# Differential-attention scores computed two heads at a time, with the PSUM bank table and the ACT/DVE step order rearranged to fit

A Trainium2 kernel in raw Bass, reviewed for correctness before it was run.

## The reference

~~~python
import math
import jax, jax.numpy as jnp
from jax import lax
import numpy as np
D_MODEL = 1024
BATCH = 1
SEQ = 256
DEPTH = 2
MLA_HEADS = 8
MLA_Q_LORA = 512
MLA_KV_LORA = 256
MLA_NOPE = 128
MLA_ROPE = 64
MLA_V = 128
ROPE_THETA = 10000.0
DIFF_HEADS = 8
DIFF_HEAD_DIM = 64
D_FF_DENSE = 2816
N_EXPERTS = 8
TOP_K = 2
D_FF_EXPERT = 3584
Q_BLOCK = 128
EPS = 1e-6
N_DENSE = (DEPTH + 1) // 2
N_MOE = DEPTH // 2
W_CQ = MLA_Q_LORA
W_CKV = MLA_KV_LORA
W_KR = MLA_ROPE
W_DQ = DIFF_HEADS * 2 * DIFF_HEAD_DIM
W_DK = DIFF_HEADS * 2 * DIFF_HEAD_DIM
W_DV = DIFF_HEADS * 2 * DIFF_HEAD_DIM
D_IN = W_CQ + W_CKV + W_KR + W_DQ + W_DK + W_DV
MLA_OUT = MLA_HEADS * MLA_V
DIFF_OUT = DIFF_HEADS * 2 * DIFF_HEAD_DIM
kernel_name = "hybrid_mla_diffattn_gated_moe_encoder"
def rms_norm(x, gain):
    xf = x.astype(jnp.float32)
    y = xf * lax.rsqrt(jnp.mean(xf * xf, axis=-1, keepdims=True) + EPS)
    return (y * gain.astype(jnp.float32)).astype(x.dtype)
def apply_rope(x, pos):
    half = x.shape[-1] // 2
    inv_freq = ROPE_THETA ** (-jnp.arange(half, dtype=jnp.float32) / half)
    ang = pos.astype(jnp.float32)[..., None] * inv_freq
    ang = ang.reshape(ang.shape[:2] + (1,) * (x.ndim - 3) + (half,))
    cos, sin = jnp.cos(ang), jnp.sin(ang)
    xf = x.astype(jnp.float32)
    x1, x2 = xf[..., :half], xf[..., half:]
    return jnp.concatenate([x1 * cos - x2 * sin, x2 * cos + x1 * sin], axis=-1).astype(x.dtype)
def alibi_slopes():
    return 2.0 ** (-8.0 * jnp.arange(1, DIFF_HEADS + 1, dtype=jnp.float32) / DIFF_HEADS)
def to_blocks(a):
    b, s = a.shape[:2]
    a = a.reshape((b, s // Q_BLOCK, Q_BLOCK) + a.shape[2:])
    return jnp.moveaxis(a, 1, 0)
def from_blocks(a):
    a = jnp.moveaxis(a, 0, 1)
    return a.reshape((a.shape[0], a.shape[1] * a.shape[2]) + a.shape[3:])
def mla_attention(c_q, c_kv, k_rope, pos, q_norm_g, kv_norm_g, w_uq, w_ukv,
                  qn_nope_g, qn_rope_g, kn_nope_g, kn_rope_g):
    b, s, _ = c_q.shape
    q = (rms_norm(c_q, q_norm_g) @ w_uq).reshape(b, s, MLA_HEADS, MLA_NOPE + MLA_ROPE)
    kv = (rms_norm(c_kv, kv_norm_g) @ w_ukv).reshape(b, s, MLA_HEADS, MLA_NOPE + MLA_V)
    q_nope = rms_norm(q[..., :MLA_NOPE], qn_nope_g)
    q_rope = apply_rope(rms_norm(q[..., MLA_NOPE:], qn_rope_g), pos)
    k_nope = rms_norm(kv[..., :MLA_NOPE], kn_nope_g)
    v = kv[..., MLA_NOPE:]
    k_r = apply_rope(rms_norm(k_rope, kn_rope_g), pos)
    scale = (MLA_NOPE + MLA_ROPE) ** -0.5
    def block(args):
        qn, qr = args
        sc = (jnp.einsum('bqhn,bkhn->bhqk', qn, k_nope)
              + jnp.einsum('bqhr,bkr->bhqk', qr, k_r))
        p = jax.nn.softmax(sc.astype(jnp.float32) * scale, axis=-1).astype(v.dtype)
        return jnp.einsum('bhqk,bkhv->bqhv', p, v)
    o = from_blocks(lax.map(block, (to_blocks(q_nope), to_blocks(q_rope))))
    return o.reshape(b, s, MLA_OUT)
def diff_attention(q, k, v, pos, qn_g, kn_g, lam_q1, lam_k1, lam_q2, lam_k2,
                   subln_g, lambda_init):
    b, s, _ = q.shape
    q = rms_norm(q.reshape(b, s, DIFF_HEADS, 2, DIFF_HEAD_DIM), qn_g)
    k = rms_norm(k.reshape(b, s, DIFF_HEADS, 2, DIFF_HEAD_DIM), kn_g)
    v = v.reshape(b, s, DIFF_HEADS, 2 * DIFF_HEAD_DIM)
    lam = (jnp.exp(jnp.sum(lam_q1.astype(jnp.float32) * lam_k1.astype(jnp.float32)))
           - jnp.exp(jnp.sum(lam_q2.astype(jnp.float32) * lam_k2.astype(jnp.float32)))
           + lambda_init)
    slopes = alibi_slopes()
    pos_f = pos.astype(jnp.float32)
    scale = DIFF_HEAD_DIM ** -0.5
    def block(args):
        qb, pq = args
        sc = jnp.einsum('bqhcd,bkhcd->bhcqk', qb, k).astype(jnp.float32) * scale
        dist = jnp.abs(pq[:, :, None] - pos_f[:, None, :])
        sc = sc - slopes[None, :, None, None, None] * dist[:, None, None]
        p = jax.nn.softmax(sc, axis=-1)
        w = (p[:, :, 0] - lam * p[:, :, 1]).astype(v.dtype)
        return jnp.einsum('bhqk,bkhv->bqhv', w, v)
    o = from_blocks(lax.map(block, (to_blocks(q), to_blocks(pos_f))))
    o = rms_norm(o, subln_g) * (1.0 - lambda_init)
    return o.reshape(b, s, DIFF_OUT)
def swiglu(h, w_gate, w_up, w_down):
    return (jax.nn.silu(h @ w_gate) * (h @ w_up)) @ w_down
def moe_swiglu(h, w_router, w_gate_e, w_up_e, w_down_e):
    b, s, d = h.shape
    t = h.reshape(b * s, d)
    logits = (t @ w_router).astype(jnp.float32)
    top_vals, top_idx = lax.top_k(logits, TOP_K)
    top_w = jax.nn.softmax(top_vals, axis=-1)
    combine = jnp.sum(jax.nn.one_hot(top_idx, N_EXPERTS, dtype=jnp.float32)
                      * top_w[..., None], axis=1).astype(t.dtype)
    out = jnp.zeros_like(t)
    for e in range(N_EXPERTS):
        y = swiglu(t, w_gate_e[e], w_up_e[e], w_down_e[e])
        out = out + combine[:, e:e + 1] * y
    return out.reshape(b, s, d)
def setup_inputs(seed: int = 0) -> dict:
    key = jax.random.key(seed)
    keys = iter(jax.random.split(key, 64))
    def w(shape, fan_in):
        return jax.random.normal(next(keys), shape, jnp.float32) * (fan_in ** -0.5)
    def gain(shape):
        return 1.0 + 0.02 * jax.random.normal(next(keys), shape, jnp.float32)
    def small(shape, std):
        return std * jax.random.normal(next(keys), shape, jnp.float32)
    L = DEPTH
    return {
        "x": jax.random.normal(next(keys), (BATCH, SEQ, D_MODEL), jnp.float32),
        "positions": jnp.broadcast_to(jnp.arange(SEQ, dtype=jnp.int32), (BATCH, SEQ)),
        "attn_norm_g": gain((L, D_MODEL)),
        "w_in": w((L, D_MODEL, D_IN), D_MODEL),
        "w_gate": w((L, D_MODEL, 2 * D_MODEL), D_MODEL),
        "mla_q_norm_g": gain((L, MLA_Q_LORA)),
        "mla_kv_norm_g": gain((L, MLA_KV_LORA)),
        "mla_w_uq": w((L, MLA_Q_LORA, MLA_HEADS * (MLA_NOPE + MLA_ROPE)), MLA_Q_LORA),
        "mla_w_ukv": w((L, MLA_KV_LORA, MLA_HEADS * (MLA_NOPE + MLA_V)), MLA_KV_LORA),
        "mla_qn_nope_g": gain((L, MLA_NOPE)),
        "mla_qn_rope_g": gain((L, MLA_ROPE)),
        "mla_kn_nope_g": gain((L, MLA_NOPE)),
        "mla_kn_rope_g": gain((L, MLA_ROPE)),
        "diff_qn_g": gain((L, DIFF_HEAD_DIM)),
        "diff_kn_g": gain((L, DIFF_HEAD_DIM)),
        "diff_lam_q1": small((L, DIFF_HEAD_DIM), 0.1),
        "diff_lam_k1": small((L, DIFF_HEAD_DIM), 0.1),
        "diff_lam_q2": small((L, DIFF_HEAD_DIM), 0.1),
        "diff_lam_k2": small((L, DIFF_HEAD_DIM), 0.1),
        "diff_subln_g": gain((L, 2 * DIFF_HEAD_DIM)),
        "w_branch_a": w((L, MLA_OUT, D_MODEL), MLA_OUT),
        "w_branch_b": w((L, DIFF_OUT, D_MODEL), DIFF_OUT),
        "w_out": w((L, D_MODEL, D_MODEL), D_MODEL),
        "ffn_norm_g": gain((L, D_MODEL)),
        "dense_w_gate": w((N_DENSE, D_MODEL, D_FF_DENSE), D_MODEL),
        "dense_w_up": w((N_DENSE, D_MODEL, D_FF_DENSE), D_MODEL),
        "dense_w_down": w((N_DENSE, D_FF_DENSE, D_MODEL), D_FF_DENSE),
        "moe_w_router": w((N_MOE, D_MODEL, N_EXPERTS), D_MODEL),
        "moe_w_gate": w((N_MOE, N_EXPERTS, D_MODEL, D_FF_EXPERT), D_MODEL),
        "moe_w_up": w((N_MOE, N_EXPERTS, D_MODEL, D_FF_EXPERT), D_MODEL),
        "moe_w_down": w((N_MOE, N_EXPERTS, D_FF_EXPERT, D_MODEL), D_FF_EXPERT),
    }
def reference(x, positions, attn_norm_g, w_in, w_gate, mla_q_norm_g, mla_kv_norm_g,
              mla_w_uq, mla_w_ukv, mla_qn_nope_g, mla_qn_rope_g, mla_kn_nope_g,
              mla_kn_rope_g, diff_qn_g, diff_kn_g, diff_lam_q1, diff_lam_k1,
              diff_lam_q2, diff_lam_k2, diff_subln_g, w_branch_a, w_branch_b, w_out,
              ffn_norm_g, dense_w_gate, dense_w_up, dense_w_down, moe_w_router,
              moe_w_gate, moe_w_up, moe_w_down):
    splits = [W_CQ, W_CQ + W_CKV, W_CQ + W_CKV + W_KR, W_CQ + W_CKV + W_KR + W_DQ,
              W_CQ + W_CKV + W_KR + W_DQ + W_DK]
    for layer in range(DEPTH):
        h = rms_norm(x, attn_norm_g[layer])
        c_q, c_kv, k_rope, dq, dk, dv = jnp.split(h @ w_in[layer], splits, axis=-1)
        o_a = mla_attention(c_q, c_kv, k_rope, positions,
                            mla_q_norm_g[layer], mla_kv_norm_g[layer],
                            mla_w_uq[layer], mla_w_ukv[layer],
                            mla_qn_nope_g[layer], mla_qn_rope_g[layer],
                            mla_kn_nope_g[layer], mla_kn_rope_g[layer])
        lambda_init = 0.8 - 0.6 * math.exp(-0.3 * layer)
        o_b = diff_attention(dq, dk, dv, positions, diff_qn_g[layer], diff_kn_g[layer],
                             diff_lam_q1[layer], diff_lam_k1[layer],
                             diff_lam_q2[layer], diff_lam_k2[layer],
                             diff_subln_g[layer], lambda_init)
        g_a, g_b = jnp.split(jax.nn.sigmoid(h @ w_gate[layer]), 2, axis=-1)
        merged = g_a * (o_a @ w_branch_a[layer]) + g_b * (o_b @ w_branch_b[layer])
        x = x + merged @ w_out[layer]
        h = rms_norm(x, ffn_norm_g[layer])
        j = layer // 2
        if layer % 2 == 0:
            x = x + swiglu(h, dense_w_gate[j], dense_w_up[j], dense_w_down[j])
        else:
            x = x + moe_swiglu(h, moe_w_router[j], moe_w_gate[j], moe_w_up[j], moe_w_down[j])
    return x
_drawn_inputs = setup_inputs
def setup_inputs(seed=0):
    import zlib
    import numpy as np
    out = dict(_drawn_inputs(seed))
    spreads = {}
    factors = {'mla_q_norm_g': 8.0,
     'mla_kv_norm_g': 8.0,
     'mla_qn_nope_g': 8.0,
     'mla_qn_rope_g': 8.0,
     'mla_kn_nope_g': 8.0,
     'mla_kn_rope_g': 4.492,
     'diff_qn_g': 2.972,
     'diff_subln_g': 3.701}
    for name, (base, spread) in spreads.items():
        noise = np.random.default_rng([zlib.crc32(name.encode()), seed]).standard_normal(out[name].shape)
        drawn = base * np.exp(spread * noise) if base else spread * noise
        out[name] = __import__('jax').numpy.asarray(drawn.astype(out[name].dtype))
    for name, factor in factors.items():
        out[name] = (out[name] * factor).astype(out[name].dtype)
    return out
~~~

## The kernel before

This version passed the check below.

Parts that the change does not touch are left out, as marked.

~~~python
from contextlib import ExitStack
import numpy as np
import concourse.bass as bass
from concourse import mybir
F32 = mybir.dt.float32
F32R = mybir.dt.float32r
BF16 = mybir.dt.bfloat16
U32 = mybir.dt.uint32
I32 = mybir.dt.int32
ALU = mybir.AluOpType
ACT = mybir.ActivationFunctionType
AX = mybir.AxisListType
P = 128
T = 256
TT = T // P
D = 1024
DB = D // P
DEPTH = 2
HEADS = 8
QLB, KLB = 4, 2
ROPE = 64
HALF = ROPE // 2
EPS = 1e-6
MLA_SCALE = float((128 + 64) ** -0.5)
DIFF_SCALE = float(64 ** -0.5)
EXPERTS = 8
EXP_CHUNKS = 3584 // 512
CAP = P
MAX_ROUNDS = -(-T // CAP)
TWO_PI_HI, TWO_PI_MID = 6.28125, 0.0019350051879882812
TWO_PI_LO = float(2 * np.pi - 6.28125 - 0.0019350051879882812)
PI_IN = 3.1415925
ROUND = 12582912.0
LAMBDA_INIT = [0.8 - 0.6 * float(np.exp(-0.3 * l)) for l in range(DEPTH)]
# ... lines 35 to 40 left out
GAIN, GAIN_COLS = columns(("attn", DB), ("ffn", DB), ("q_lat", QLB), ("kv_lat", KLB), ("qn", 1), ("kn", 1),
                          ("dq", 1), ("dk", 1), ("sub", 1))
CONST, CONST_COLS = columns(("ident", P), ("gains", DEPTH * GAIN_COLS), ("slope", HEADS), ("inv_freq", HALF), ("rope_g", DEPTH * 2 * ROPE),
                            ("before", P), ("ones", P), ("slot_no", CAP), ("first_wins", EXPERTS), ("row_no", TT))
STAT, STAT_COLS = columns(("kv", TT), ("kr", TT), ("cq", TT), ("dq0", 16), ("dk0", 16), ("qr", 16), ("qn0", 8),
                          ("kn0", 8), ("kn1", 8), ("qn1", 8), ("dq1", 16), ("dk1", 16), ("ob", 16))
GROUP = dict(kv=256, kr=64, cq=512, dq0=64, dk0=64, qr=64, qn0=128, kn0=128, kn1=128, qn1=128, dq1=64, dk1=64, ob=128)
PIECES = dict(cq=(0, 3), kv=(1, 2), dq0=(4, 5), dk0=(6, 7), qr=(8,), v=(9,), qn0=(10,), kn=(11,),
              dv0=(12, 13), qn1=(14,), dq1=(15, 16), dv1=(17, 18), dk1=(19, 20), g0=(21, 22), g1=(23, 24), g2=(25, 26),
              g3=(27, 28), a0=(29, 30), a1=(31, 32), b0=(33, 34), b1=(35, 36), o=(37, 38, 39, 40))
ATT_PIECES = 41
FF_CHUNKS = 6
DENSE = [("g", 0, 0), ("g", 0, 1), ("u", 0, 0), ("u", 0, 1)]
# ... lines 54 to 56 left out
DENSE_AT = ATT_PIECES
ATT_AT = [0, ATT_PIECES + len(DENSE)]
PRE = 2 * ATT_PIECES + len(DENSE)
PIECE = 2048
KV_WIDTH = KLB * P + ROPE
RAW, HIGH = 6, 4
# ... lines 63 to 67 left out
SUMMED = ("dq0", "dk0", "qr", "qn0", "kn0", "kn1", "qn1", "dq1", "dk1")
SQUARED = ("kv", "cq", "dq0", "dk0", "qr", "qn0", "kn0", "kn1", "qn1", "dq1", "dk1")
SCALED = ("kv", "cq", "dq0", "dk0", "qn0", "kn0", "kn1", "qn1", "dq1", "dk1")
CHUNKS = ("kv", "cq", "dq0", "dk0", "qr", "qn0", "kn0", "kn1", "qn1", "dq1", "dk1")
OPERANDS = ("KR", "dq0a", "dq0b", "dk0a", "dk0b", "qn0a", "qn0b", "qra", "qrb", "kn0a", "kn0b", "kn1a", "kn1b",
            "qn1a", "qn1b", "dq1a", "dq1b", "dk1a", "dk1b")
FROM_LATENTS = ("qr", "qn0", "qn1", "kn0", "kn1")
VALUES = ("v0.0", "v0.1", "v1.0", "v1.1", "dv0.0", "dv0.1", "dv1.0", "dv1.1")
def nth(order, l, name):
    return l * len(order) + order.index(name) + 1
BANKS = ("proj0", "proj1", "proj2", "score0", "score1", "trans0", "trans1", "ctx")
def bank_table():
# ... lines 80 to 83 left out
            used[bank] += 1
    def turns(l, which):
        put(l, "trans0", which + "0")
        put(l, "score0", which + "1")
        put(l, "trans0", which + "2")
        put(l, "score1", which + "3")
    for l in range(DEPTH):
        turns(l, "x")
        put(l, "proj0", "cq.0", "qr.0", "kn1.0")
        put(l, "proj1", "cq.1", "qr.1", "kn1.1")
        if l == 0:
            put(l, "proj2", "blank")
        put(l, "proj2", "kv.0", "dk0.0", "qn0.0", "dv0.0")
        put(l, "ctx", "kv.1", "dk0.1", "qn0.1", "dv0.1", *(f"C{u}" for u in range(2 * HEADS)), "b0.1", "o1.0")
        put(l, "score0", "dq0.0", "v0.0", "v1.0", "kn0.0")
        put(l, "score1", "dq0.1", "v0.1", "v1.1", "kn0.1")
        for h in range(HEADS):
            put(l, f"score{h % 2}", f"S{h}")
        for d in range(HEADS):
            put(l, "score0", f"E{d}.0")
            put(l, "score1", f"E{d}.1")
        n = 2
        for name in ("qn1", "dq1", "dv1", "dk1", "g0", "g1", "g2", "g3", "a0"):
            for t in range(TT):
                put(l, f"proj{n % 3}", f"{name}.{t}")
                n += 1
        put(l, "proj2", "a1.0")
        put(l, "score0", "a1.1")
        put(l, "score1", "b0.0")
        put(l, "proj0", "b1.0")
        put(l, "proj1", "b1.1")
        put(l, "proj2", "o1.1")
        turned = ["KV", "cqa", "cqb", "KR", "dq0a", "dq0b", "dk0a", "dk0b", "qn0a", "qn0b", "qra", "qrb", "kn0a",
                  "kn0b", "kn1a", "kn1b"]
        for u in range(2 * HEADS):
            turned += [f"W{u}"] + {1: ["qn1a", "qn1b"], 3: ["dq1a", "dq1b"], 8: ["dk1a", "dk1b"]}.get(u, [])
        turned += ["ob0", "ob1", "ob2", "ob3", "m0", "m1", "m2", "m3"]
        for n, name in enumerate(turned):
            put(l, f"trans{n % 2}", name)
        put(l, "score0", "o0.0")
        put(l, "score1", "o0.1")
        turns(l, "f")
        if l % 2 == 0:
            n = 0
            for c in range(FF_CHUNKS):
                for m in "gu":
                    for t in range(TT):
                        put(l, f"proj{n % 3}", f"ff{m}{c}.{t}")
                        n += 1
                put(l, "trans0", *(f"h{c}.{j}" for j in range(2 if c < FF_CHUNKS - 1 else 1)))
            put(l, "score0", "acc0.0")
            put(l, "score1", "acc0.1")
            put(l, "trans1", "acc1.0")
            put(l, "ctx", "acc1.1")
        else:
            put(l, "trans1", "logit")
            put(l, "proj1", "warm")
            put(l, "proj2", "rank")
    return jobs, used
JOBS, MOE_START = bank_table()
GRAN = 2048
GRANS = EXPERTS * EXP_CHUNKS * 6
PER_EXPERT = EXP_CHUNKS * 6
WS, HS = 14, 6
EARLY = 3
# ... lines 149 to 163 left out
MOE_USES = dict(ctx=(9, 1), trans1=(9, 1), proj2=(10, 1), score0=(9, 1), score1=(8, 1))
COMBINED = ((("ctx", EXPERTS), ("trans1", EXPERTS)), (("score0", EXPERTS), ("proj2", EXPERTS + 1)))
STORED = EXPERTS - 1
ZERO_ROW = STORED * CAP
# ... lines 168 to 170 left out
SBUF_AT = 16512
def build(nc, x_rows, pos_row, pos_col, const, lam_vecs, w_pre, ffn_row, w_router, w_exp, out, h_rows, y_rows):
    with ExitStack() as ctx:
        def sem(name):
            return ctx.enter_context(nc.semaphore(name))
# ... lines 176 to 213 left out
        K = 1024
# ... lines 215 to 264 left out
        G = place("G", [TT, CAP], base + 100 * K)
        S = place("S", [T], base + 102 * K, F32R)
# ... lines 267 to 272 left out
        ps = {b: ctx.enter_context(nc.psum_tensor(f"ps_{b}", [P, 2 * T], F32)) for b in BANKS}
# ... lines 274 to 455 left out
        def _(pe):
# ... lines 457 to 465 left out
            def take(bank, n):
                pe.wait_ge(free[bank], n + 1)
                return ps[bank]
            def open_(l, name):
                return take(*JOBS[l, name])
            def mm(o, lhsT, rhs, k, n):
# ... lines 472 to 474 left out
                return m
            def three(o, x_h, x_l, w_h, w_l, first, last):
                m = nc.tensor.matmul(o, x_h, w_h, start=first, stop=False)
                pay(m)
                m2 = nc.tensor.matmul(o, x_l, w_h, start=False, stop=False)
                return m2, nc.tensor.matmul(o, x_h, w_l, start=False, stop=last)
            def product(l, job, g, t, x, k0, nk, w, c0=0, pitch=None, first=False, last=False, ends=False):
                bank, n = JOBS[l, job]
                o = take(bank, n) if first else ps[bank]
# ... lines 484 to 489 left out
                if ends:
                    m2.then_inc(hi_used, 1)
                if last:
                    m.then_inc(full[bank], 1)
                    if ends:
                        release(piece_used)
# ... lines 496 to 499 left out
            def turn(l, job, srcs):
                bank, n = JOBS[l, job]
                o = take(bank, n)
                for b, src in enumerate(srcs):
                    m = nc.tensor.transpose(o[:, b * P:(b + 1) * P], src, c_("ident"))
                    if b < len(srcs) - 1:
                        pay(m)
                m.then_inc(full[bank], 1)
            def warm(l, job, n):
                bank, k = JOBS[l, job]
                o = take(bank, k)
                for i in range(n):
                    m = nc.tensor.transpose(o[:, 0:P], c_("ident"), c_("ident"))
                    if i == n - 2:
                        m.then_inc(full[bank], 1)
                m.then_inc(free[bank], 1)
            def multiply_blank(n, ends=False):
                bank, _ = JOBS[0, "blank"]
                for i in range(n):
                    m = nc.tensor.matmul(ps[bank][:, 0:P], blank[:], blank[:], start=True, stop=True)
                    if ends and i == n - 2:
                        m.then_inc(full[bank], 1)
                if ends:
                    m.then_inc(free[bank], 1)
            def blocks_of(rows, blocks):
                return [rows[:, t, k * P:(k + 1) * P] for k in blocks for t in range(TT)]
# ... lines 526 to 533 left out
            def turn_z(l, z, job, blocks):
# ... lines 535 to 538 left out
                else:
                    pe.wait_ge(scaled, nth(SCALED, l, z))
                turn(l, job, blocks_of(zbuf(l, z), blocks))
            h, lat, oaT, obT, mgT = ((hT_hi, hT_lo), (lat_hi, lat_lo), (oaT_hi, oaT_lo), (obT_hi, obT_lo),
                                     (mgT_hi, mgT_lo))
            def attention(l):
# ... lines 545 to 571 left out
                            c == 1 and t == TT - 1)
                def turn_both(name):
                    turn_z(l, name, name + "a", (0, 1))
                    turn_z(l, name, name + "b", (2, 3))
                def pair_scores(u):
                    i = u // 4
                    for name in ("KR", "qrb", f"qn{i}b", f"kn{i}b"):
                        pe.wait_ge(operand, nth(OPERANDS, l, name))
                    pair = [(v, open_(l, f"S{v}"), slice(64 * (v % 2), 64 * (v % 2) + 64)) for v in (u, u + 1)]
                    for v, o, _ in pair:
                        for q in range(TT):
                            mm(o[:, q * T:(q + 1) * T], qnT[:, v, q * P:(q + 1) * P], knT[:, v], q, 4)
                    for q in range(TT):
                        for v, o, r in pair:
                            m = mm(o[:, q * T:(q + 1) * T], qrT[r, v // 2, q * P:(q + 1) * P], krT[r, :], TT + q, 4)
                            if q == TT - 1:
                                m.then_inc(full[JOBS[l, f"S{v}"][0]], 1)
                def scores(u):
                    d = u - HEADS
                    pe.wait_ge(operand, nth(OPERANDS, l, f"dk{d // 4}b"))
                    for c in range(2):
                        bank, _ = JOBS[l, f"E{d}.{c}"]
                        o = open_(l, f"E{d}.{c}")
                        r = slice(64 * c, 64 * c + 64)
                        for q in range(TT):
                            m = mm(o[:, q * T:(q + 1) * T], dqT[r, d, q * P:(q + 1) * P], dkT[r, d], 0, 1)
                        m.then_inc(full[bank], 1)
                def turn_prob(u):
                    if u < HEADS:
                        pe.wait_ge(mla_prob, l * HEADS + u + 1)
                        src = prob[:, u % 2]
                    else:
                        pe.wait_ge(diff_prob, l * HEADS + u - HEADS + 1)
                        src = dprob[:, u % 2, 0]
                    turn(l, f"W{u}", [src[:, q, k * P:(k + 1) * P] for k in range(TT) for q in range(TT)])
                def weigh(u):
                    pe.wait_ge(probT_ready, l * 2 * HEADS + u + 1)
                    o = open_(l, f"C{u}")
                    if u < HEADS:
                        pe.wait_ge(value, nth(VALUES, l, f"v{u // 4}.1"))
                        for k in range(TT):
                            m = mm(o[:, 0:T], blk(v_mla[:, k], u), probT[:, u % 2, k], k, TT)
                    else:
                        d = u - HEADS
                        pe.wait_ge(value, nth(VALUES, l, f"dv{d // 4}.1"))
                        for q in range(TT):
                            for k in range(TT):
                                m = mm(o[:, q * P:(q + 1) * P], probT[:, u % 2, k, q * P:(q + 1) * P],
                                       blk(v_diff[:, k], d), k, TT)
                    m.then_inc(full["ctx"], 1)
                if l == 0:
                    turn_x(l, "x", 0)
# ... lines 624 to 667 left out
                proj("dv0", 0, 0)
                turn_both("qn0")
                proj("dv0", 1, 0)
                turn_both("qr")
                proj("dv0", 0, 1)
                turn_both("kn0")
                proj("dv0", 1, 1)
                pair_scores(0)
                whole("qn1", 0)
                turn_both("kn1")
                whole("qn1", 1)
                beside = [(name, t) for name in ("dq1", "dv1", "dk1", "g0", "g1", "g2", "g3", "a0") for t in range(TT)]
                rows_of = {"a0": oaT}
                def half(u, part):
                    name, t = beside[u - 1]
                    proj(name, part, t, rows_of.get(name, h))
                last = 2 * HEADS - 1
                for u in range(1, last + 1):
                    if u >= HEADS:
                        scores(u)
                    elif u % 2 == 0:
                        pair_scores(u)
                    if u == last:
                        pe.wait_ge(oa_ready, l * HEADS + HEADS)
                    half(u, 0)
                    turn_prob(u - 1)
                    turned = {2: "qn1", 4: "dq1", 9: "dk1"}.get(u)
                    if turned:
                        turn_z(l, turned, turned + "a", (0, 1))
                    half(u, 1)
                    if turned:
                        turn_z(l, turned, turned + "b", (2, 3))
                    weigh(u - 1)
                half(last + 1, 0)
                turn_prob(last)
                half(last + 1, 1)
                weigh(last)
                proj("a1", 0, 0, oaT)
                proj("a1", 1, 0, oaT)
                proj("a1", 0, 1, oaT)
# ... lines 708 to 805 left out
            def route(l):
                pe.wait_ge(row_in, 32)
                o = open_(l, "logit")
                for k in range(DB):
# ... lines 810 to 816 left out
                    for t in range(TT):
                        m = mm(o[:, t * EXPERTS:(t + 1) * EXPERTS], hT32[:, k, t * P:(t + 1) * P], blk(wr, k, EXPERTS),
                               k + t, DB + TT - 1)
                m.then_inc(full["trans1"], 1)
                settle()
                warm(l, "warm", 20)
                pe.wait_ge(sel_ready, 1)
                o = open_(l, "rank")
                E = EXPERTS
                mm(o[:, 0:E], ranks[:, 0], selb[:, 0:E], 0, 1)
                mm(o[:, E:2 * E], ranks[:, 0], selb[:, E:2 * E], 0, 2)
                mm(o[:, E:2 * E], ranks[:, 1], selb[:, 0:E], 1, 2)
                mm(o[:, 2 * E:4 * E], ranks[:, 1], selb[:, 0:2 * E], 0, 1).then_inc(full["proj2"], 1)
            def gather(bank_value):
                pe.wait_ge(rows_gained, 1)
                pe.wait_ge(gather_ready, 1)
                for half, bank in enumerate(("ctx", "trans1")):
                    o = take(bank, bank_value(bank))
                    for b in range(4):
                        for t in range(TT):
                            c = (half * 4 + b) * P
                            m = mm(o[:, b * CAP:(b + 1) * CAP], htok[:, t, c:c + P], G[:, t], t, TT)
                    m.then_inc(full[bank], 1)
            def turn_rows(number, bank_value):
                pe.wait_ge(herow_in, number)
                for half, bank in enumerate(("ctx", "trans1")):
                    o = take(bank, bank_value(bank))
                    for b in range(4):
                        c = (half * 4 + b) * P
                        m = nc.tensor.transpose(o[:, b * CAP:(b + 1) * CAP], herow[:, c:c + P], c_("ident"))
                    m.then_inc(full[bank], 1)
            def slot_columns(ready, value):
                pe.wait_ge(weights_ready, ready)
                o = take("proj2", value)
                for t in range(TT):
                    m = mm(o[:, 0:2], G[:, t], pair[:, t], t, TT)
                m.then_inc(full["proj2"], 1)
            def scatter_matrix(value):
                o = take("proj2", value)
                for t in range(TT):
                    m = nc.tensor.transpose(o[:, t * P:(t + 1) * P], G[:, t], c_("ident"))
                m.then_inc(full["proj2"], 1)
            def combine(t, half, bank, value):
                o = take(bank, value)
# ... lines 861 to 864 left out
                else:
                    m = mm(o[:], S[:, t * P:(t + 1) * P].bitcast(F32), y_sent[:, c], 0, 1)
                m.then_inc(full[bank], 1)
            def experts(rnd):
                def three(o, a_hi, a_lo, w_h, w_l, first, last):
                    m = nc.tensor.matmul(o, a_hi, w_h, start=first, stop=False)
                    if owed:
# ... lines 872 to 877 left out
                def project(m_, s, e):
                    o = take(f"proj{m_}", step_use(f"proj{m_}", s, rnd, e))
                    for half in range(2):
# ... lines 881 to 887 left out
                        if half == 0:
                            m.then_inc(gran_done, 1)
                    m.then_inc(full[f"proj{m_}"], 1)
                    release(gran_done)
                def hid_parts(s, e):
                    return hidT_end if isinstance(e, int) and e and s == EXP_CHUNKS - 1 else (hidT_hi, hidT_lo)
                def turn(s, e):
                    pe.wait_ge(hid_ready, step_use("hid", s + 1, rnd, e))
                    o = take("trans0", step_use("trans0", s, rnd, e))
                    for f in range(4):
                        m = nc.tensor.transpose(o[:, f * CAP:(f + 1) * CAP], hid_e[:, f * P:(f + 1) * P], c_("ident"))
                        if owed and f < 3:
                            m.then_inc(owed.pop(0), 1)
                    m.then_inc(full["trans0"], 1)
                def down(s, k0, e):
                    c = s % EXP_CHUNKS
# ... lines 904 to 908 left out
                    if isinstance(e, int) and e and c == EXP_CHUNKS - 1:
                        parts = [granule(k0 + half, e) for half in range(2)]
                        for b in range(2):
                            for f in range(4):
# ... lines 913 to 916 left out
                                if b and f == 1:
                                    m.then_inc(gran_done, 1)
                            m.then_inc(full[f"score{b}"], 1)
                        release(gran_done)
                        return
                    for half in range(2):
# ... lines 923 to 928 left out
                        for k, b in order:
# ... lines 930 to 933 left out
                            if c == EXP_CHUNKS - 1 and f == 3:
                                m.then_inc(full[f"score{b}"], 1)
                        if half == 0 or c < EXP_CHUNKS - 1:
                            m.then_inc(gran_done, 1)
# ... lines 938 to 996 left out
        def _(act):
            def fresh(bank, n):
                act.wait_ge(full[bank], n + 1)
                return ps[bank]
            def of(l, name):
                return fresh(*JOBS[l, name])
            def gave(l, name):
                act.drain().then_inc(free[JOBS[l, name][0]], 1)
            A = nc.scalar.activation
            exp_ln = "natural_log_exp_and_others"
# ... lines 1007 to 1018 left out
            def turned_x(l, name, j):
                o = of(l, f"{name}{j}")
                for b in range(2):
                    k = 2 * j + b
                    A(hT_hi[:, k], o[:, b * T:(b + 1) * T], ACT.Identity,
                      scale=g_(l, "attn" if name == "x" else "ffn", k)).then_inc(h_hi_ready, 1)
            def roots(y, parts):
                act.drain()
# ... lines 1027 to 1060 left out
            def squares(l, name, tiles=range(TT)):
# ... lines 1062 to 1064 left out
                for t in tiles:
                    o = of(l, f"{name}.{t}")
                    A(sq[:, t], o[:], ACT.Square).then_inc(sq_ready, 1)
            def roots_of(l, name):
                act.wait_ge(summed, nth(SUMMED, l, name))
                act.wait_ge(rsx_ready, 2 * l + 1)
                a, b = STAT[name]
# ... lines 1072 to 1078 left out
            def turned_lat(l, job, at, n):
                o = of(l, job)
                for b in range(n):
                    i = at + b
                    gain = g_(l, "kv_lat", i) if i < KLB else g_(l, "q_lat", i - KLB)
                    A(lat_hi[:, i], o[:, b * T:(b + 1) * T], ACT.Identity, scale=gain).then_inc(lat_hi_ready, 1)
            def turned_op(l, z, tensor, gain=None, first=0):
                for j, half in enumerate("ab"):
                    o = of(l, z + half)
# ... lines 1088 to 1090 left out
                    else:
                        m = A(dst, o[:], ACT.Copy)
                    m.then_inc(operand, 1)
                    gave(l, z + half)
            def values(l, job, dst, t):
# ... lines 1096 to 1102 left out
            def attention(l):
# ... lines 1104 to 1180 left out
                o = of(l, "KR")
                A(krT[:], o[:, 0:T], ACT.Copy).then_inc(operand, 1)
                gave(l, "KR")
                hi(at + 9)
# ... lines 1185 to 1214 left out
                diff_values(0, 1)
                exps(0)
                turned_op(l, "kn1", knT, "kn", 4)
                for u in range(1, 2 * HEADS):
                    if 2 <= u < HEADS + 2:
                        high_oa(u - 2)
                    if u >= HEADS + 2:
                        ob_sums(u - 2 - HEADS)
                    if u == 1:
                        squares(l, "qn1")
                    if u in (2, 3):
                        squares(l, "dq1", (u - 2,))
                    if u in (4, 5):
                        diff_values(1, u - 4)
                    if u in (6, 7):
                        squares(l, "dk1", (u - 6,))
                    if u >= HEADS:
                        gate_rows((u - HEADS) // TT, u % TT)
                    hi(at + 16 + u)
                    if u == 1:
                        turned_prob(u - 1)
                    for v, name in ((1, "qn1"), (3, "dq1"), (7, "dk1")):
                        if u == v:
                            roots_of(l, name)
                    if u == HEADS:
                        turned_prob(u - 1)
                    exps(u)
                    if u not in (1, HEADS):
                        turned_prob(u - 1)
                    if u == 2:
                        turned_op(l, "qn1", qnT, "qn", 4)
                    if u == 4:
                        turned_op(l, "dq1", dqT, "dq", 4)
                    if u == 9:
                        turned_op(l, "dk1", dkT, "dk", 4)
                last = 2 * HEADS - 1
                ob_sums(HEADS - 2)
                hi(at + 32)
                turned_prob(last)
                ob_sums(HEADS - 1)
                c = slice(*STAT["ob"])
                roots(ry[:, c], [(ss[:, c], ry[:, c], P, eps[:, 0:1])]).then_inc(ob_squared, 1)
                hi(at + 33)
                act.drain()
                A(gates[:].rearrange("p a b -> p (a b)"), gates[:].rearrange("p a b -> p (a b)"), ACT.Sigmoid)\
                    .then_inc(gate_ready, 1)
# ... lines 1261 to 1293 left out
            def dense(l):
# ... lines 1295 to 1299 left out
                def gate_out(c):
                    w = 512 if c < FF_CHUNKS - 1 else 256
                    for t in range(TT):
                        o = of(l, f"ffg{c}.{t}")
                        if c:
                            act.wait_ge(ff_hid, 2 * (c - 1) + t + 1)
                        A(silu[:, t, 0:w], o[:, 0:w], ACT.Silu, scale=rsx[:, 2 * l + 1, t:t + 1]).then_inc(ff_silu, 1)
                        gave(l, f"ffg{c}.{t}")
                def turned_hid(c):
# ... lines 1309 to 1356 left out
            def scatter_matrix(value):
                o = fresh("proj2", value)
                A(S[:], o[:, 0:T], ACT.Copy).then_inc(scatter_ready, 1)
                act.drain().then_inc(free["proj2"], 1)
            def experts(rnd):
                def high(k, e):
# ... lines 1363 to 1367 left out
                def silu_of_gate(s, e):
                    o = fresh("proj0", step_use("proj0", s, rnd, e))
                    act.wait_ge(hid_ready, step_use("hid", s, rnd, e))
                    A(silu_e[:], o[:], ACT.Silu).then_inc(silu_ready, 1)
                    act.drain().then_inc(free["proj0"], 1)
                def turned(s, e):
                    o = fresh("trans0", step_use("trans0", s, rnd, e))
                    x_h = hidT_end[0] if isinstance(e, int) and e and s == EXP_CHUNKS - 1 else hidT_hi
                    A(x_h[:].rearrange("p a b -> p (a b)"), o[:], ACT.Copy).then_inc(hidT_hi_ready, 1)
                def outputs(e):
                    act.wait_ge(y_stored, along(16, rnd, 16 * STORED, e, 16))
                    for b in range(2):
                        y = y_hi if isinstance(e, int) and b == 0 else y_sent
                        o = fresh(f"score{b}", bank_use(f"score{b}", 0, rnd, e))
                        A(y[:, b * 512:(b + 1) * 512], o[:], ACT.Identity, scale=w_now[:, 0:1]).then_inc(y_hi_ready, 1)
                        if not isinstance(e, int) or b:
                            act.drain().then_inc(free[f"score{b}"], 1)
                def step(s, e, more_steps=True):
                    down0, next0 = first_gran(s) + 4, first_gran(s + 1)
# ... lines 1387 to 1437 left out
            act.preload_act_table(ACT.Silu)
            act.wait_ge(full["trans1"], MOE_START["trans1"])
            act.wait_ge(full["proj2"], MOE_START["proj2"])
            experts(0)
            act.wait_ge(rounds_ready, 1)
# ... lines 1443 to 1447 left out
        def _(dve):
            V = nc.vector
            def fresh(bank, n):
                dve.wait_ge(full[bank], n + 1)
                return ps[bank]
            def of(l, name):
                return fresh(*JOBS[l, name])
            def gave(l, name):
                dve.drain().then_inc(free[JOBS[l, name][0]], 1)
            def then(*ops):
                for op in ops:
# ... lines 1459 to 1496 left out
            def factors(l, *names):
                dve.wait_ge(squared, nth(SQUARED, l, names[0]))
                for name in names:
                    a, b = STAT[name]
# ... lines 1501 to 1506 left out
            def group_sums(l, name, tiles=range(TT)):
                a, b = STAT[name]
                n = (b - a) // TT
                for t in tiles:
                    dve.wait_ge(sq_ready, TT * (nth(SUMMED, l, name) - 1) + t + 1)
                    m = V.tensor_reduce(ss[:, a + t * n:a + (t + 1) * n], groups(sq[:, t], GROUP[name]), AX.X, ALU.add)
                    if t == TT - 1:
# ... lines 1514 to 1518 left out
            def emptied(l, name):
                job = zbuf_before(l, name)
                if job:
                    fresh(*job)
            def scale(l, name):
                factors(l, name)
                emptied(l, name)
# ... lines 1526 to 1604 left out
                dve.drain()
            def attention(l):
                at = ATT_AT[l]
                def top(u):
                    if u < HEADS:
                        n = 2 * (u % 2)
                        o = of(l, f"S{u}")
                        V.tensor_reduce(mx[:, n:n + 2], o[:].rearrange("p (q t) -> p q t", t=T), AX.X, ALU.max)
                        dve.drain()
                        V.tensor_scalar(nmx[:, n:n + 2], mx[:, n:n + 2], -MLA_SCALE, None, ALU.mult)\
                            .then_inc(mla_max, 1)
                        return
                    d = u - HEADS
                    slope = c_("slope")[:, d:d + 1]
                    for c in range(2):
                        o = of(l, f"E{d}.{c}")
                        V.scalar_tensor_tensor(dprob[:, d % 2, c].rearrange("p a b -> p (a b)"),
                                               dist[:].rearrange("p a b -> p (a b)"), slope, o[:], ALU.mult, ALU.add)\
                            .then_inc(free[f"score{c}"], 1)
                    dve.drain()
                    n = 4 + 4 * (d % 2)
                    V.tensor_reduce(mx[:, n:n + 4], dprob[:, d % 2].rearrange("p c q t -> p (c q) t"), AX.X, ALU.max)
                    dve.drain()
                    V.tensor_scalar(nmx[:, n:n + 4], mx[:, n:n + 4], -DIFF_SCALE, None, ALU.mult).then_inc(diff_max, 1)
                def weights(u):
                    if u < HEADS:
                        n = 2 * (u % 2)
                        dve.wait_ge(mla_exp, l * HEADS + u + 1)
                        V.reciprocal(rcp[:, n:n + 2], sums[:, n:n + 2])
                        dve.drain()
                        for q in range(TT):
                            m = V.tensor_scalar(prob[:, u % 2, q], prob[:, u % 2, q], rcp[:, n + q:n + q + 1], None,
                                                ALU.mult)
                        m.then_inc(mla_prob, 1)
                        return
                    d = u - HEADS
                    n = 4 + 4 * (d % 2)
# ... lines 1642 to 1712 left out
                lo(at + 15)
                lo(at + 16)
                if l == 0:
                    lambda_factors()
                top(0)
                weights(0)
                for u in range(1, 2 * HEADS):
                    if 2 <= u < HEADS + 2:
                        low_oa(u - 2)
                    if u >= HEADS + 2:
                        ob_copy(u - 2 - HEADS)
                    if u == 1:
                        group_sums(l, "qn1")
                    if u in (2, 3):
                        group_sums(l, "dq1", (u - 2,))
                    if u in (6, 7):
                        group_sums(l, "dk1", (u - 6,))
                    top(u)
                    lo(at + 16 + u)
                    for v, name in ((1, "qn1"), (3, "dq1"), (7, "dk1")):
                        if u == v:
                            scale(l, name)
                    weights(u)
                ob_copy(HEADS - 2)
                lo(at + 32)
                ob_copy(HEADS - 1)
                dve.wait_ge(ob_squared, l + 1)
                a, b = STAT["ob"]
                V.tensor_scalar(ms[:, a:b], ss[:, a:b], 1.0 / P, EPS, ALU.mult, ALU.add)
                refine(ms, ry, rq, a, b)
                for t in range(TT):
                    V.tensor_tensor(groups(ob[:, t], P), groups(ob[:, t], P), factor("ob", t, P), ALU.mult)\
                        .then_inc(ob_scaled, 1)
                lo(at + 33)
                def low_ob(j):
                    o = of(l, f"ob{j}")
                    dve.wait_ge(ob_hi_ready, l * DB + 2 * j + 2)
                    for b in range(2):
# ... lines 1751 to 1868 left out
            def route(l):
# ... lines 1870 to 1873 left out
                E = EXPERTS
# ... lines 1875 to 1911 left out
                V.scalar_tensor_tensor(l2, oh1, -3.0e38, lg, ALU.mult, ALU.add)
                dve.drain().then_inc(free["trans1"], 1)
                best(l2, 2, 1, oh2)
                V.tensor_tensor(sel, oh1, oh2, ALU.add).then_inc(sel_ready, 1)
# ... lines 1916 to 1936 left out
            def count_rounds(l):
                E = EXPERTS
# ... lines 1939 to 1971 left out
            def slot_columns(value):
                o = fresh("proj2", value)
                V.tensor_copy(idx[:], o[:, 1:2]).then_inc(idx_ready, 1)
                V.tensor_copy(w_next[:], o[:, 0:1])
                dve.drain().then_inc(free["proj2"], 1)
            def weights_on():
                V.tensor_copy(w_now[:], w_next[:])
                dve.drain()
            def low_outputs(number):
                dve.wait_ge(y_hi_ready, number(1))
                half = slice(0, 512)
                V.scalar_tensor_tensor(y_lo[:, half], ps["score0"][:], w_now[:, 0:1], y_hi[:, half].bitcast(F32),
                                       ALU.mult, ALU.subtract).then_inc(y_ready, 1)
                dve.drain().then_inc(free["score0"], 1)
            def gathered(value, halves=(0, 1)):
                for half, bank in zip(halves, (("ctx", "trans1")[h] for h in halves)):
# ... lines 1988 to 1991 left out
                    m.then_inc(he_ready, 1)
                    dve.drain().then_inc(free[bank], 1)
            def back_rows():
                slots8 = slots_of[:, :, 0:EXPERTS]
# ... lines 1996 to 2025 left out
            def experts(rnd):
                def low(k, e):
                    dve.wait_ge(gran_hi, gran(k + 1, rnd, e))
                    V.tensor_tensor(w_low[k % WS], w_raw[k % WS], w_hi[k % HS][:].bitcast(F32), ALU.subtract)\
                        .then_inc(gran_lo, 1)
                def turned(s, e):
                    dve.wait_ge(hidT_hi_ready, step_no(s + 1, rnd, e))
                    x_h, x_l = hidT_end if isinstance(e, int) and e and s == EXP_CHUNKS - 1 else (hidT_hi, hidT_lo)
                    V.tensor_tensor(x_l[:].rearrange("p a b -> p (a b)"), ps["trans0"][:],
                                    x_h[:].rearrange("p a b -> p (a b)").bitcast(F32), ALU.subtract)\
                        .then_inc(hid_turned, 1)
                    dve.drain().then_inc(free["trans0"], 1)
                def hidden(s, e):
                    o = fresh("proj1", step_use("proj1", s, rnd, e))
                    dve.wait_ge(silu_ready, step_use("silu", s + 1, rnd, e))
                    V.tensor_tensor(hid_e[:], o[:], silu_e[:], ALU.mult).then_inc(hid_ready, 1)
                    dve.drain().then_inc(free["proj1"], 1)
                def step(s, e, more_steps=True):
                    down0, next0 = first_gran(s) + 4, first_gran(s + 1)
# ... lines 2045 to 2107 left out
                for half in range(2):
                    for t, (bank, k) in enumerate(COMBINED[half]):
                        o = fresh(bank, bank_use(bank, k, rnd))
                        a = x_tok[:, t, half * 512:(half + 1) * 512]
                        V.tensor_tensor(a, a, o[:], ALU.add).then_inc(rows_out[t][half], 1)
                        dve.drain().then_inc(free[bank], 1)
                place8 = slots_of[:, :, 0:EXPERTS]
                dve.drain()
# ... lines 2116 to 2134 left out
        def _(pool):
            G_ = nc.gpsimd
# ... lines 2137 to 2164 left out
            for l in range(DEPTH):
# ... lines 2166 to 2171 left out
                bank, n = zbuf_before(l, "qr")
                pool.wait_ge(full[bank], n + 1)
                for t in range(TT):
                    pool.wait_ge(rope_in, TT * l + t + 1)
# ... lines 2176 to 2253 left out
def layout(a):
    f = {k: np.asarray(v) for k, v in a.items()}
    L = DEPTH
# ... lines 2257 to 2300 left out
    E, C = EXPERTS, EXP_CHUNKS
# ... lines 2302 to 2313 left out
def kernel(**inputs):
# ... lines 2315 to 2318 left out
    args = [nc.dram_tensor(k, v.shape, mybir.dt.from_np(v.dtype), kind="ExternalInput").ap() for k, v in arrays.items()]
    out = nc.dram_tensor("out_rows", (T, D), F32, kind="ExternalOutput").ap()
    h_rows = nc.dram_tensor("h_rows", (T, D), F32).ap()
    y_rows = nc.dram_tensor("y_rows", (ZERO_ROW + 1, D), F32).ap()
# ... lines 2323 to 2326 left out
~~~

## The change

The PE now computes the differential-attention scores of two heads in one burst on every even step, as `pair_scores` already does for the MLA heads. The second head of each pair goes to `proj2` and `trans1`. To free those banks, the gate and `a0` projections alternate between `proj0` and `proj1`, and the late probability transposes all use `trans0`. ACT and DVE finish `dk1` earlier in step 7, and ACT turns the previous probabilities before the exponentials on odd steps, so the PE has fewer waits in the second half of the attention loop.

~~~diff
--- before.py
+++ after.py
@@ -98,29 +98,36 @@
         put(l, "score0", "dq0.0", "v0.0", "v1.0", "kn0.0")
         put(l, "score1", "dq0.1", "v0.1", "v1.1", "kn0.1")
         for h in range(HEADS):
             put(l, f"score{h % 2}", f"S{h}")
-        for d in range(HEADS):
-            put(l, "score0", f"E{d}.0")
-            put(l, "score1", f"E{d}.1")
         n = 2
-        for name in ("qn1", "dq1", "dv1", "dk1", "g0", "g1", "g2", "g3", "a0"):
+        for name in ("qn1", "dq1", "dv1", "dk1"):
             for t in range(TT):
                 put(l, f"proj{n % 3}", f"{name}.{t}")
                 n += 1
+        for name in ("g0", "g1", "g2", "g3", "a0"):
+            for t in range(TT):
+                put(l, f"proj{1 - t}", f"{name}.{t}")
+        for d in range(0, HEADS, 2):
+            put(l, "score0", f"E{d}.0")
+            put(l, "score1", f"E{d}.1")
+            put(l, "proj2", f"E{d + 1}.0")
         put(l, "proj2", "a1.0")
         put(l, "score0", "a1.1")
         put(l, "score1", "b0.0")
         put(l, "proj0", "b1.0")
         put(l, "proj1", "b1.1")
         put(l, "proj2", "o1.1")
         turned = ["KV", "cqa", "cqb", "KR", "dq0a", "dq0b", "dk0a", "dk0b", "qn0a", "qn0b", "qra", "qrb", "kn0a",
                   "kn0b", "kn1a", "kn1b"]
-        for u in range(2 * HEADS):
-            turned += [f"W{u}"] + {1: ["qn1a", "qn1b"], 3: ["dq1a", "dq1b"], 8: ["dk1a", "dk1b"]}.get(u, [])
-        turned += ["ob0", "ob1", "ob2", "ob3", "m0", "m1", "m2", "m3"]
+        for u in range(HEADS - 1):
+            turned += [f"W{u}"] + {1: ["qn1a", "qn1b"], 3: ["dq1a", "dq1b"]}.get(u, [])
         for n, name in enumerate(turned):
             put(l, f"trans{n % 2}", name)
+        put(l, "trans0", "W7", "W8", "dk1b", *(f"W{u}" for u in range(HEADS + 1, 2 * HEADS)))
+        put(l, "trans1", "E1.1", "dk1a", "E3.1", "E5.1", "E7.1")
+        for n, name in enumerate(("ob0", "ob1", "ob2", "ob3", "m0", "m1", "m2", "m3")):
+            put(l, f"trans{1 - n % 2}", name)
         put(l, "score0", "o0.0")
         put(l, "score1", "o0.1")
         turns(l, "f")
         if l % 2 == 0:
@@ -586,17 +593,16 @@
                             m = mm(o[:, q * T:(q + 1) * T], qrT[r, v // 2, q * P:(q + 1) * P], krT[r, :], TT + q, 4)
                             if q == TT - 1:
                                 m.then_inc(full[JOBS[l, f"S{v}"][0]], 1)
                 def scores(u):
-                    d = u - HEADS
-                    pe.wait_ge(operand, nth(OPERANDS, l, f"dk{d // 4}b"))
-                    for c in range(2):
-                        bank, _ = JOBS[l, f"E{d}.{c}"]
-                        o = open_(l, f"E{d}.{c}")
+                    first = u - HEADS
+                    pe.wait_ge(operand, nth(OPERANDS, l, f"dk{first // 4}b"))
+                    pairs = [(d, c, open_(l, f"E{d}.{c}")) for d in (first, first + 1) for c in range(2)]
+                    for d, c, o in pairs:
                         r = slice(64 * c, 64 * c + 64)
                         for q in range(TT):
                             m = mm(o[:, q * T:(q + 1) * T], dqT[r, d, q * P:(q + 1) * P], dkT[r, d], 0, 1)
-                        m.then_inc(full[bank], 1)
+                        m.then_inc(full[JOBS[l, f"E{d}.{c}"][0]], 1)
                 def turn_prob(u):
                     if u < HEADS:
                         pe.wait_ge(mla_prob, l * HEADS + u + 1)
                         src = prob[:, u % 2]
@@ -682,12 +688,10 @@
                     name, t = beside[u - 1]
                     proj(name, part, t, rows_of.get(name, h))
                 last = 2 * HEADS - 1
                 for u in range(1, last + 1):
-                    if u >= HEADS:
-                        scores(u)
-                    elif u % 2 == 0:
-                        pair_scores(u)
+                    if u % 2 == 0:
+                        scores(u) if u >= HEADS else pair_scores(u)
                     if u == last:
                         pe.wait_ge(oa_ready, l * HEADS + HEADS)
                     half(u, 0)
                     turn_prob(u - 1)
@@ -1229,18 +1233,21 @@
                     if u in (6, 7):
                         squares(l, "dk1", (u - 6,))
                     if u >= HEADS:
                         gate_rows((u - HEADS) // TT, u % TT)
+                    if u == 7:
+                        roots_of(l, "dk1")
                     hi(at + 16 + u)
                     if u == 1:
                         turned_prob(u - 1)
-                    for v, name in ((1, "qn1"), (3, "dq1"), (7, "dk1")):
+                    for v, name in ((1, "qn1"), (3, "dq1")):
                         if u == v:
                             roots_of(l, name)
-                    if u == HEADS:
+                    turn_first = u == HEADS or (u > HEADS and u % 2 == 1)
+                    if turn_first:
                         turned_prob(u - 1)
                     exps(u)
-                    if u not in (1, HEADS):
+                    if u > 1 and not turn_first:
                         turned_prob(u - 1)
                     if u == 2:
                         turned_op(l, "qn1", qnT, "qn", 4)
                     if u == 4:
@@ -1619,9 +1626,9 @@
                     for c in range(2):
                         o = of(l, f"E{d}.{c}")
                         V.scalar_tensor_tensor(dprob[:, d % 2, c].rearrange("p a b -> p (a b)"),
                                                dist[:].rearrange("p a b -> p (a b)"), slope, o[:], ALU.mult, ALU.add)\
-                            .then_inc(free[f"score{c}"], 1)
+                            .then_inc(free[JOBS[l, f"E{d}.{c}"][0]], 1)
                     dve.drain()
                     n = 4 + 4 * (d % 2)
                     V.tensor_reduce(mx[:, n:n + 4], dprob[:, d % 2].rearrange("p c q t -> p (c q) t"), AX.X, ALU.max)
                     dve.drain()
@@ -1727,10 +1734,12 @@
                         group_sums(l, "dq1", (u - 2,))
                     if u in (6, 7):
                         group_sums(l, "dk1", (u - 6,))
                     top(u)
+                    if u == 7:
+                        scale(l, "dk1")
                     lo(at + 16 + u)
-                    for v, name in ((1, "qn1"), (3, "dq1"), (7, "dk1")):
+                    for v, name in ((1, "qn1"), (3, "dq1")):
                         if u == v:
                             scale(l, name)
                     weights(u)
                 ob_copy(HEADS - 2)
~~~

## The check

The check is the build for the chip, then a run in the instruction-level simulator with its race detector on. The run must end, and the outputs must be finite and agree with the reference within bounds. The ways it can end:

A. it passes
B. a data race: two accesses to the same memory (SBUF, PSUM or DRAM) that nothing orders, a PSUM bank conflict among them
C. a semaphore race: a wait that different increments can meet, or an increment or clear that is not ordered with a wait and can change what the wait sees
D. deadlock or hang: instructions wait on each other for ever, whether the build finds the cycle, the simulator stops, or the run times out
E. NaN or inf turns up in an output or on the way
F. wrong values: finite, but they differ from the reference by more than the check allows
G. a read of memory that was never written or still holds another tile's data, or an access out of bounds
H. the build refuses the kernel: no space, an operand or instruction that the hardware rules do not allow, or a check of the builder such as low-precision accumulation
I. the chip stops the program with an error

## The review, before the run

**Bank table against PE order.** Every `take` waits for `free[bank] >= n + 1`, so each bank's table order must equal PE program order.
- `proj2`: `dk1.0` (step 5), E1.0, E3.0, E5.0, E7.0 (steps 8, 10, 12, 14), then `a1.0`. Matches.
- `proj1`: `dv1.1` (4), `g0.0` (7), `g1.0` (9), … `a0.0` (15). `proj0`: `dk1.1` (6), `g0.1` (8), … `a0.1` (16). Both match.
- `trans0`: W6 (7), W7 (8), W8 and `dk1b` (9), W9 … W15. Matches.
- `trans1`: W5 (6), E1.1 (8), `dk1a` (9), E3.1, E5.1, E7.1. Matches.
- `score0`/`score1`: S6/S7, then E of even heads, then `a1.1`/`b0.0`. Matches.

`MOE_START` comes from the same table. The visible hard-coded release of E, `free[f"score{c}"]`, now goes through `JOBS`.

**Deadlock.** `scores(8)` opens four banks before any matmul.
- `score0`/`score1` are given back by ACT's `exps(6)` and `exps(7)`, `trans1` by `turned_prob(5)`, and `proj2` by DVE's `scale(l, "dk1")` in step 7.
- That scale needs `roots_of` (ACT step 7), which needs `group_sums` (DVE step 7, before `top(7)`). None of them needs PE step 8.
- Step 9: `dk1a` needs E1.1 read by `top(9)`. `top(9)` needs only E1 and `low_oa(7)`, whose C7 comes from PE step 8. `dk1b` needs W8 emptied, and ACT does `turned_prob(8)` before `exps(9)`. No cycle.
- Step 10: `scores(10)` needs `dk1a` given back by `turned_op` in ACT step 9, and E1.0 by `top(9)`. Both are available.
- Later even steps need `top(u-1)`, which the old single-head code needed too.
- With all W on `trans0`, W(u-1) needs `turned_prob(u-2)`, already forced by `weigh(u-2)` one step earlier.
- The gate banks rotate over two: `gate_rows` in ACT step v empties the job of PE step v-1, before PE step v+1 reuses that bank.

`turned_prob(u-1)` runs once per step: u=1 early, u=8 and odd u>8 before `exps`, the rest after.

**`dprob` reuse.** This is the main danger. E of the odd head is now full before PE runs `turn_prob(u-1)`, which still reads the same `dprob` half. E3 is done at the start of PE step 10, and W9 is read from `dprob[:, 1]` later in that step. The full count of E3 no longer protects the buffer.

DVE step 11 calls `ob_copy(1)` before `top(11)`. That waits for C9, and `weigh(9)` follows `turn_prob(9)` on the PE. Likewise `ob_copy(3)`/C11 guards `top(13)`, and `ob_copy(5)`/C13 guards `top(15)`. `top(9)` sits behind `low_oa(7)`/C7. The ordering is as strong as before.

**Other buffers.** `mx`/`nmx` keep their parity, and `weights(u-2)` has already waited for the exponentials that read them. `probT` is overwritten only after W(u) is full, which follows `weigh(u-2)`. `turned_op` for `dk1` writes the upper heads, while E0–E3 read `dkT[r, d]` with d below 4. Heads 4 and up wait for `dk1b`.

**Semaphores.** `free["trans1"]` and `free["proj2"]` have one use outstanding at a time. A mixture of ACT and DVE increments is therefore ordered through the PE's takes. `full` for each E pair is raised on the correct bank.

**PSUM rules and numerics.** Each E job is 512 fp32 columns in one bank, with complete start/stop groups. The two 64-row tiles of a head go to different banks. The arithmetic is unchanged.

**Least trusted place.** The hidden consumers of `a0`, `b1`, `ob` and `m` see swapped banks or, for `b1`, a new job ahead of it: `b1.0` now follows `a0.1` on `proj0`. Consuming one tile entirely before the other would hang there, and a hard-coded bank parity would name the wrong bank. The visible helpers `of` and `gave` go through `JOBS`, and the natural consumption order is by column half, so this looks safe.

Chances: A 86%, B 4%, C 1%, D 6%, E 0.5%, F 1.5%, G 0.5%, H 0.4%, I 0.1%.

Forecast: A

## The result

The version passed the check. It also gave the right result on a Trainium2 chip.

## Which parts matter

Each of these was run through the same check:

- the change without its part at lines 102 to 106 (from `for d in range(HEADS):`) of the kernel before: deadlocked ("DeadlockException: Deadlock detected! / simulate(): machine quiescent with 36 timeline(s) still parked — deadlock: /   core 0 I-10880: parked on SemWait { wait: SyncWait { sync_type: semaphore, id: 107, ant_name: Some("ctx_full"), wait_mode: sem_ge_imm, wait_value: Some(11), wait_reg: None }, receive_overhead_ns: 11 }")
- the change without its part at lines 590 to 598 (from `d = u - HEADS`) of the kernel before: deadlocked ("DeadlockException: Deadlock detected! / simulate(): machine quiescent with 54 timeline(s) still parked — deadlock: /   core 0 I-10859: parked on SemWait { wait: SyncWait { sync_type: semaphore, id: 102, ant_name: Some("proj2_full"), wait_mode: sem_ge_imm, wait_value: Some(9), wait_reg: None }, receive_overhead_ns: 7 }")
- the change without its part at lines 1623 to 1732 (from `.then_inc(free[f"score{c}"], 1)`) of the kernel before: deadlocked ("DeadlockException: Deadlock detected! / simulate(): machine quiescent with 45 timeline(s) still parked — deadlock: /   core 0 I-10926: parked on SemWait { wait: SyncWait { sync_type: semaphore, id: 107, ant_name: Some("ctx_full"), wait_mode: sem_ge_imm, wait_value: Some(13), wait_reg: None }, receive_overhead_ns: 7 }")

## Why

Three things must agree: the order of jobs in each bank's table, the order in which the PE takes them, and the bank that each reader gives back. `take` waits with `pe.wait_ge(free[bank], n + 1)`, and a reader waits with `wait_ge(full[bank], n + 1)`. The PE is in order, so a misplaced job or a missing release can stop everything behind it.

**The table.** The run without lines 102 to 106 keeps the old entries for E, g0–g3 and a0, and the new loops then enter those names again.
- The body of `put` is partly left out. If the later entry replaces the earlier one, `g0.0` on `proj1` sits four places too high, behind the old `g0.0`, `g1.1`, `g3.0` and `a0.1`.
- In PE step 7, `half(7, 0)` takes `g0.0` before `turn_prob(6)` and `weigh(6)`. No job is issued under those four entries, so the take cannot be met and C6 is never written.
- The report shows a wait for `ctx_full` at 11. In layer 0, `ctx` holds `kv.1`, `dk0.1`, `qn0.1`, `dv0.1`, C0 and so on. Entry 10, which raises `full` to 11, is C6. Its readers, judging by their names (the bodies are left out), come in step 8 (`high_oa(6)`, `low_oa(6)`), after the PE's stop.

**Two heads per burst.** The new loop calls `scores(u)` only when `u % 2 == 0`, so the body must issue both heads. The run without lines 590 to 598 keeps the one-head body.
- In layer 0, `proj2` holds `blank`, `kv.0`, `dk0.0`, `qn0.0`, `dv0.0`, `qn1.0`, `dq1.1`, `dk1.0`, then E1.0 as entry 8. The reported wait for `proj2_full` at 9 is E1.0, which DVE's `top(9)` reads.
- The PE should have issued E1.0 in step 8 and never does.

**The release.** `.then_inc(free[JOBS[l, f"E{d}.{c}"][0]], 1)` gives back the bank that was read.
- In the run without lines 1623 to 1732, reading E1.1 raises `free["score1"]` instead of `free["trans1"]`. The next `trans1` job is `dk1a`, taken in PE step 9 before `weigh(8)`, so C8 is never written.
- The report shows a wait for `ctx_full` at 13, which is entry 12, C8. The code order places that reader at `ob_copy(0)` in DVE step 10.
- This run also restored the old place of `scale(l, "dk1")`. A reader that has reached C8 is past C7. C7 comes from `weigh(7)`, after `scores(8)` had taken `proj2`. So the restored `scale` order does not explain the stop.

**`dprob`.** E3 is now full before the PE transposes W9 out of `dprob[:, 1]`, so E3's count no longer protects that half from `top(11)`. `ob_copy(u - 2 - HEADS)` stands before `top(u)`. If `ob_copy(1)` waits for C9, then `weigh(9)`, and before it `turn_prob(9)`, are done. The body of `ob_copy` is left out. The passing run, with the race detector on, agrees. Moving `ob_copy` after `top` would remove this guard (not run).

**Four banks per pair.** E0.0, E0.1, E1.0 and E1.1 go to `score0`, `score1`, `proj2` and `trans1`. The halves `slice(64 * c, 64 * c + 64)` are different row tiles. The Trainium skill's PSUM page says writes from different row tiles into one bank and quadrant at the same time collide, and here they do not share a bank.

**Not settled.** No run isolates the new order of `turned_prob` and `exps` in ACT, the earlier `roots_of(l, "dk1")`, or the swapped banks of `ob` and `m`. The body of `exps` is left out. If `exps(9)` waits for `top(9)`, then it needs E1 and, through `low_oa(7)`, C7, both issued in PE step 8, so the old order shows no cycle there (not run). Speed is not shown.

## On a chip

The version gave the right result on a Trainium2 chip, so little is left open for these inputs, though the report does not say how many runs were made. The Trainium skill's PSUM page says overlapping access to one bank and quadrant by two engines raises an error and can corrupt data. Here `free` and `full`, counted per bank, order the PE against the readers; where ACT and DVE read the same job in a bank, other semaphores must order them.

## The review in hindsight

The forecast was right. The deciding step was laying each bank's table beside PE program order ("each bank's table order must equal PE program order") and noting that the release of E "now goes through `JOBS`". The runs with the table part and the release part left out deadlocked. The `trans1` order it wrote down (W5, E1.1, `dk1a`) accounts for the second of these stops.

It also found that E3's full count no longer protects `dprob` and named `ob_copy` as the new guard. It stated "That waits for C9" as a fact although the body of `ob_copy` is left out, so that should have been marked as inferred.

One true statement in the deadlock section seems not to be needed. It cites "ACT does `turned_prob(8)` before `exps(9)`" as part of the reason there is no cycle. If `exps(9)` waits for `top(9)` (its body is left out), the E1 and C7 behind that come from PE step 8, so the opposite order shows no cycle either (not run).

Its least trusted place, the hidden consumers of `a0`, `b1`, `ob` and `m`, held.

## What to carry to other kernels

When jobs move to other PSUM banks, write out each bank's job list in table order. Compare it with the in-order engine's program order, and check that every release by a reader is of the bank it actually read. A name entered twice, a job never issued, or a release on the old bank each ended here in a deadlock. To read such a report, count the bank's table up to the wait value: that names the missing job, and the engine that should have issued it may have stopped earlier, on another bank.
